# Two-layer transformer: gated window attention, then latent attention, with adaptive modulation

A Trainium2 kernel in Tile, and a series of changes to it. Each change is traced through the code, then its result is given.

The kernel emits its work from one Python queue: `step` runs weight pieces in order, while `pend` holds deferred work, such as transposes, that `run_due` emits by the model clock `clock[0]` and that `ensure`, `flush`, `pump` and `until` can emit earlier. Most large products are three matmuls over a high and a low part, such as `split` makes, accumulated in PSUM tiles of tags `mm` and `s`; tag `tp` takes mostly transposes. Layer 0 builds queries, keys and values over five groups of input rows, runs window attention per head pair, gates it and projects it into `x1`; layer 1 does the same with latent projections and writes `out`. Tile derives the semaphores from tile accesses and gives each tile a slot of its tag at its first write, so slot counts and emission order decide whether the schedule can finish.

## The inputs

The reference program's inputs, by name, type and shape:

~~~text
x: float32 [1, 256, 2048]
c: float32 [1, 2048]
ctx: float32 [1, 256, 2048]
c_ctx: float32 [2048]
norm_g: float32 [2, 2048]
ada_w: float32 [2, 2048, 6144]
ada_b: float32 [2, 6144]
swa_w_in: float32 [1, 2048, 5120]
swa_q_g: float32 [1, 128]
swa_k_g: float32 [1, 128]
swa_sink: float32 [1, 16]
swa_w_out: float32 [1, 2048, 2048]
mla_w_in: float32 [1, 2048, 2880]
mla_qa_g: float32 [1, 512]
mla_kva_g: float32 [1, 256]
mla_w_qb: float32 [1, 512, 3072]
mla_w_kvb: float32 [1, 256, 4096]
mla_qn_nope_g: float32 [1, 128]
mla_qn_pe_g: float32 [1, 64]
mla_kn_nope_g: float32 [1, 128]
mla_kn_pe_g: float32 [1, 64]
mla_w_out: float32 [1, 2048, 2048]
hyena_w_in: float32 [0, 2048, 8192]
hyena_conv_w: float32 [0, 3, 6144]
hyena_conv_b: float32 [0, 6144]
hyena_f_w1: float32 [0, 33, 64]
hyena_f_b1: float32 [0, 64]
hyena_f_w2: float32 [0, 64, 64]
hyena_f_b2: float32 [0, 64]
hyena_f_freq: float32 [0, 2, 64]
hyena_f_w3: float32 [0, 64, 8192]
hyena_skip: float32 [0, 2, 2048]
hyena_w_out: float32 [0, 2048, 2048]
diff_w_in: float32 [0, 2048, 8192]
diff_q_g: float32 [0, 128]
diff_k_g: float32 [0, 128]
diff_lq1: float32 [0, 128]
diff_lk1: float32 [0, 128]
diff_lq2: float32 [0, 128]
diff_lk2: float32 [0, 128]
diff_subln_g: float32 [0, 256]
diff_w_out: float32 [0, 2048, 2048]
~~~

## The kernel

This version passes the check below. Parts that the changes do not touch are left out, as marked.

~~~python
import numpy as np
from contextlib import ExitStack
import concourse.bacc as bacc
import concourse.bass as bass
import concourse.tile as tile
from concourse import mybir
from concourse.bass_utils import run_bass_kernel_spmd
from concourse._compat import with_exitstack
F32 = mybir.dt.float32
F32R = mybir.dt.float32r
BF16 = mybir.dt.bfloat16
AF = mybir.ActivationFunctionType
ALU = mybir.AluOpType
AX = mybir.AxisListType.X
PSUM = bass.MemoryType.PSUM
P = 128
KT = 16
D = 2048
NX = 256
NT = 512
HQ = 16
EPS = 1e-6
GROUPS = [(0, 1), (1, 2), (3, 3), (6, 4), (10, 6)]
BATCHES = [(0, 1), (1, 2), (3, 1), (4, 2), (6, 4), (10, 4), (14, 2)]
KEEP = 3
EARLY = 3
LAT_PREP, LAT_T, LAT_M, LAT_KV, LAT_Q = 11.0, 7.0, 3.5, 7.0, 9.0
PAIR, PAIR_LAST, PER_M = 36.4, 27.0, 16.0
def _ada_shape(b):
    m = -(-2 * b // 4)
    return m, 2 * b // m, 2 * b * P, KT * 2 * b * P // 512
def _win_pieces():
    out = []
    for k0, nk in GROUPS:
        for c in range(6):
            for u in range(0, nk, 2):
                out.append((k0 + u, min(2, nk - u), c))
    return out
@with_exitstack
def tile_hybrid_two_layer(ctx: ExitStack, tc: tile.TileContext, a: dict):
    nc = tc.nc
    PE, V, S, G = nc.tensor, nc.vector, nc.scalar, nc.gpsimd
    cp = ctx.enter_context(tc.tile_pool(name="cp", bufs=1))
    hp = ctx.enter_context(tc.tile_pool(name="hp", bufs=32))
    ap_ = ctx.enter_context(tc.tile_pool(name="accp", bufs=24))
    bp = ctx.enter_context(tc.tile_pool(name="bp", bufs=8))
    wp = ctx.enter_context(tc.tile_pool(name="wp", bufs=4))
    sp = ctx.enter_context(tc.tile_pool(name="sp", bufs=2))
    pm = ctx.enter_context(tc.tile_pool(name="pm", bufs=4, space=PSUM))
    pt_ = ctx.enter_context(tc.tile_pool(name="ptp", bufs=2, space=PSUM))
    ps_ = ctx.enter_context(tc.tile_pool(name="psp", bufs=2, space=PSUM))
    uid = [0]
    def nm(s):
        uid[0] += 1
        return f"{s}{uid[0]}"
    def const(name, shape, dt=F32):
        t = cp.tile(shape, dt, tag=name, name=name)
        nc.sync.dma_start(t, a[name])
        return t
    def tmp():
        return sp.tile([P, 512], F32, tag="t2k", name=nm("t"), bufs=4)
    def small(n, tag):
        return sp.tile([P, n], F32, tag=tag, name=nm(tag), bufs=6)
    def mmps():
        return pm.tile([P, 512], F32, tag="mm", name=nm("mm"))
    def tpps():
        return pt_.tile([P, 512], F32, tag="tp", name=nm("tp"))
    def sps():
        return ps_.tile([P, 512], F32, tag="s", name=nm("s"))
    def htile():
        return hp.tile([P, 512], F32R, tag="h", name=nm("h"))
    def atile(dt=F32):
        return ap_.tile([P, 512], dt, tag="acc", name=nm("acc"))
    def ktile(dt=F32R):
        return bp.tile([P, 512], dt, tag="k", name=nm("k"))
    def qtile(dt=F32R):
        return bp.tile([P, 512], dt, tag="q", name=nm("q"), bufs=4)
    def ntile(dt=F32):
        return sp.tile([P, 256], dt, tag="kn", name=nm("kn"), bufs=3)
    def f(t):
        return t.bitcast(F32)
    def split(src, hi, lo):
        S.copy(hi, src)
        V.tensor_tensor(lo, src, f(hi), op=ALU.subtract)
    clock = [0.0]
    pend = []
    queue = []
    head = [0]
    done = set()
    cur = [None]
    AHEAD_DMA, AHEAD_SPLIT, AHEAD_K = 3, 1, 5
    def mm(ps, l, r, start, stop, **k):
        PE.matmul(ps, lhsT=l, rhs=r, start=start, stop=stop, **k)
        n = 1
        for d in r.shape[1:]:
            n *= d
        clock[0] += (n / 2400.0 + 0.003) * (4 if l.dtype == F32 else 1)
    def mm3(ps, lh, ll, rh, rl, first, last):
        mm(ps, lh, rh, first, False)
        mm(ps, lh, rl, False, False)
        mm(ps, ll, rh, False, last)
    def tr(dst, src):
        PE.transpose(dst, src, ident)
        clock[0] += 0.109
    def defer(us, fn, key=None):
        pend.append((clock[0] + us, fn, key))
    def run_due():
        while True:
            due = [e for e in pend if e[0] <= clock[0]]
            if not due:
                return
            e = min(due, key=lambda x: x[0])
            pend.remove(e)
            e[1]()
    def ensure(key):
        for e in [x for x in pend if x[2] == key]:
            if e in pend:
                pend.remove(e)
                e[1]()
    def flush():
        while pend:
            e = min(pend, key=lambda x: x[0])
            pend.remove(e)
            e[1]()
    def piece(src, n, gen, split_it=True, key=None):
        queue.append(dict(src=src, n=n, gen=gen, split=split_it, key=key))
    def call(fn, key=None):
        queue.append(dict(src=None, gen=fn, key=key))
    def ahead():
# ... lines 130 to 132 left out
        for j in range(i, min(len(queue), i + 40)):
# ... lines 134 to 137 left out
            if "raw" not in t and n[kind] <= wk[kind]:
                if kind == "w":
                    t["raw"] = wp.tile([P, 1024], F32, tag="raw", name=nm("raw"))
# ... lines 141 to 145 left out
        for j in range(i, min(len(queue), i + 40)):
# ... lines 147 to 151 left out
            if "w" not in t:
                c = t["n"]
                hi = wp.tile([P, 1024], F32R, tag="whi", name=nm("whi"), bufs=2)
                lo = wp.tile([P, 1024], F32R, tag="wlo", name=nm("wlo"), bufs=2)
# ... lines 156 to 158 left out
    def step():
        if cur[0] is None:
            if head[0] >= len(queue):
                return False
            t = queue[head[0]]
            if t.get("wait") and t["wait"] not in done:
                return False
            ahead()
# ... lines 167 to 182 left out
        return True
    def pump(end):
        while clock[0] < end:
            run_due()
            if clock[0] >= end:
                break
            if not step():
                if not pend:
                    break
                e = min(pend, key=lambda x: x[0])
                pend.remove(e)
                e[1]()
    def until(key):
        while key not in done:
            run_due()
            if not step():
                if not pend:
                    raise AssertionError(key)
                e = min(pend, key=lambda x: x[0])
                pend.remove(e)
                e[1]()
    def rsq(dst, src, n, eps):
        V.tensor_scalar(dst, src, eps, None, ALU.add)
        G.tensor_tensor(dst, dst, mhalf[:, :n], op=ALU.pow)
    mhalf = cp.tile([P, 16], F32, tag="mhalf", name="mhalf")
    V.memset(mhalf, -0.5)
    ones = cp.tile([P, P], F32, tag="ones", name="ones")
# ... lines 210 to 212 left out
    sil = cp.tile([P, KT, 32], F32, tag="sil", name="sil")
# ... lines 214 to 236 left out
    ada = [cp.tile([P, 2, 48], F32, tag=f"ada{i}", name=f"ada{i}") for i in range(2)]
    def ada_finish(ps, layer, cols, m, then):
# ... lines 239 to 242 left out
        V.tensor_copy(sb[:np_, :m * P], ps[:np_, :m * P])
        def later():
            tp = tpps()
            for i in range(m):
                tr(tp[:, i * P:(i + 1) * P], sb[:, i * P:(i + 1) * P])
            tpv = tp.rearrange("p (i c) -> p c i", c=P)
            for j, cs in enumerate(cols):
                i = 0
                while i < len(cs):
                    e = i + 1
                    while e < len(cs) and cs[e] == cs[e - 1] + 1:
                        e += 1
                    c0, n = cs[i], e - i
                    V.tensor_tensor(ada[layer][:, :, c0:c0 + n], tpv[:, 32 * j:32 * j + 2, i:e],
                                    adab[:, layer, c0:c0 + n].unsqueeze(1).to_broadcast([P, 2, n]),
                                    op=ALU.add)
                    i = e
            then()
# ... lines 261 to 266 left out
    def mm_ada(ps, ck, j, w, n):
        mm(ps[32 * j:32 * j + 32, :n], sil[:, ck, :], w, ck == 0, ck == KT - 1,
           tile_position=(0, 32 * j))
        clock[0] -= 0.75 * (n / 600.0)
    def ada_first_tasks(bi):
# ... lines 272 to 277 left out
        def gen(q):
            def g(w):
                if q == 0:
                    box["ps"] = sps()
                for u in range(512 // n):
                    ck, j = divmod(q * (512 // n) + u, ng)
                    mm_ada(box["ps"], ck, j, w[:, u * n:(u + 1) * n], n)
                yield
            return g
        for q in range(npc):
            src = a["ada0"][off + q * P * 512:off + (q + 1) * P * 512].rearrange("(p n) -> p n", p=P)
            out.append(dict(src=src, n=512, gen=gen(q), split=False, key=None, kind="k"))
        def fin():
            cols = []
            for j in range(ng):
                cols.append([k0 + nt if nt < b else 16 + k0 + nt - b
                             for nt in range(j * m, (j + 1) * m)])
            defer(1.5, ada_finish(box["ps"], 0, cols, m, lambda: ada_g(0, k0, b)), ("ada0", bi))
        out.append(dict(src=None, gen=fin, key=None))
        return out
    def ada_rest_tasks(bi, psf):
        layer = 0 if bi == 0 else 1
        off = 32 if bi in (0, 3) else (0 if bi == 1 else 16)
        box = {}
        out = []
        def gen(ck, hf):
            def g(w):
                if ck == 0 and hf == 0:
                    box["ps"] = psf()
                for jj in range(2):
                    mm_ada(box["ps"], ck, hf * 2 + jj, w[:, jj * 512:(jj + 1) * 512], 512)
                yield
            return g
        for ck in range(KT):
            for hf in range(2):
                out.append(dict(src=a["ada1"][bi, ck, hf], n=1024, gen=gen(ck, hf), split=False,
                                key=None))
        def fin():
            cols = [[off + 4 * j + i for i in range(4)] for j in range(4)]
            then = (lambda: ada_g(1, 0, KT)) if bi == 2 else (lambda: None)
            defer(1.5, ada_finish(box["ps"], layer, cols, 4, then), ("ada1", bi))
        out.append(dict(src=None, gen=fin, key=("adarest", bi)))
        return out
    def merge(main, side):
        out, k = [], 0
        for i, t in enumerate(main):
            out.append(t)
            want = (i + 1) * len(side) // len(main)
            while k < want:
                out.append(side[k])
                k += 1
        return out
    def rms_bcast(sq, t0, nt, then, wait=1.5):
        tp = tpps()
        for t in range(nt):
            sl = slice((t0 + t) * P, (t0 + t + 1) * P)
            mm(tp[:, t:t + 1], sq[:, sl], ones[:, 0:1], True, True)
        r = small(4, "rr")
        V.tensor_scalar(r[:, :nt], tp[:, 0:nt], 1.0 / D, EPS, ALU.mult, ALU.add)
        G.tensor_tensor(r[:, :nt], r[:, :nt], mhalf[:, :nt], op=ALU.pow)
        dg = tmp()
        V.tensor_tensor(dg[:, :nt * P].rearrange("p (t c) -> p t c", t=nt),
                        ident.unsqueeze(1).to_broadcast([P, nt, P]),
                        r[:, :nt].unsqueeze(2).to_broadcast([P, nt, P]), op=ALU.mult)
        def later():
            rp = tpps()
            mm(rp[:, :nt * P], ones, dg[:, :nt * P], True, True)
            rb = qtile(F32)
            S.copy(rb[:, :nt * P], rp[:, :nt * P])
            then(rb)
        defer(wait, later, "rms")
    def norm_mod(dst_hi, dst_lo, src, rb, layer, v, kt):
        t = tmp()[:, :NX]
# ... lines 351 to 368 left out
    def qkv_piece(gi, k0, nk, kt0, n, c):
        def g(wh, wl):
            if kt0 == k0:
                cps[c] = [mmps() for _ in range(4)]
            for u in range(n):
                kt = kt0 + u
                hh, hl = h[kt]
                ws = slice(u * 512, (u + 1) * 512)
                for t in range(4):
                    ts_ = slice(t * P, (t + 1) * P)
                    mm3(cps[c][t], hh[:, ts_], hl[:, ts_], wh[:, ws], wl[:, ws],
                        kt == k0, kt == k0 + nk - 1)
                    yield
        return g
    def qkv_evac(gi, c):
        def g():
            for t in range(4):
                if gi == 0:
                    acc[c, t] = atile()
                    S.copy(acc[c, t], cps[c][t])
                else:
                    V.tensor_tensor(acc[c, t], acc[c, t], cps[c][t], op=ALU.add)
                if gi == len(GROUPS) - 1 and c >= 2:
                    d = tc.dram_tile([P, 512], F32, name=nm("spill"))
                    nc.sync.dma_start(d, acc[c, t])
                    acc[c, t] = d
            if gi == len(GROUPS) - 1 and c == 0:
                swa_kv(0)
            if gi == len(GROUPS) - 1 and 2 <= c:
                swa_q(0, c - 2)
# ... lines 399 to 402 left out
            def g(w, kt=kt):
                make_h0(kt, w)
                return
                yield
            out.append(dict(src=a["xT"][:, kt, :], n=512, gen=g, split=False, key=None, kind="k"))
        return out
    def force(bi):
        return dict(src=None, gen=lambda: ensure(("ada0", bi)), key=None)
# ... lines 411 to 413 left out
    nsink = cp.tile([P, HQ], F32, tag="nsink", name="nsink")
    V.tensor_scalar(nsink, sinkb, -1.0, None, ALU.mult)
    masks = const("masks", [P, 3, P], BF16)
    def rope_table(name, src, g, dim):
        qr = dim // 4
        t = cp.tile([P, 2, 2, dim], F32, tag=name, name=name)
# ... lines 420 to 449 left out
    def sumsq(src, nh, dim, dst, scale):
        scr = tmp()
        for j in range(nh):
            S.activation(scr[:, :dim], src[:, j * dim:(j + 1) * dim], AF.Square, scale=scale,
                         accum_out=dst[:, j:j + 1])
    def pv_t(pa, nk):
        out = []
        for kp in range(nk // 2):
            tp = tpps()
            for u in range(2):
                for w in range(2):
                    tr(tp[:, (u * 2 + w) * P:(u * 2 + w + 1) * P],
                       pa[w][:, (2 * kp + u) * P:(2 * kp + u + 1) * P])
            ph = sp.tile([P, 512], F32R, tag="pth", name=nm("pth"), bufs=2)
            pl = sp.tile([P, 512], F32R, tag="ptl", name=nm("ptl"), bufs=2)
            split(tp, ph, pl)
            out.append((ph, pl))
        return out
    def pv_m(pts, vs, ops):
        nk = 2 * len(pts)
        for kp, (ph, pl) in enumerate(pts):
            for u in range(2):
                kk = 2 * kp + u
                vh, vl = vs(kk)
                sl = slice(u * 256, (u + 1) * 256)
                mm3(ops, vh, vl, ph[:, sl], pl[:, sl], kk == 0, kk == nk - 1)
    kT, vt, kvacc, qT, sg = {}, {}, {}, {}, {}
    def reload(c, t):
        t2 = atile()
        nc.sync.dma_start(t2, acc[c, t])
        return t2
    def swa_kv(g):
# ... lines 482 to 503 left out
        for t in range(4):
            ts_ = slice(t * P, (t + 1) * P)
            split(kvacc[t][:, gv], vh[:, ts_], vl[:, ts_])
        def later():
            tp = tpps()
            for t in range(4):
                ts_ = slice(t * P, (t + 1) * P)
                tr(tp[:, ts_], kn[:, ts_])
            split(tp, kh, kl)
# ... lines 513 to 515 left out
    def swa_q(p, t):
        g, pr = divmod(p, 2)
        cs = slice(pr * 256, (pr + 1) * 256)
        if g == 0:
            q = acc[1, t][:, cs]
        else:
            q = ntile()
            nc.sync.dma_start(q, acc[(2, 4, 5)[g - 1], t][:, cs])
        ss = small(4, "ss")
        sumsq(q, 2, P, ss, P ** -0.5)
        rq = sp.tile([P, 2], F32, tag="rq", name=nm("rq"), bufs=6)
        V.tensor_scalar(rq, ss[:, :2], float(P), EPS * P, ALU.mult, ALU.add)
        G.tensor_tensor(rq, rq, mhalf[:, :2], op=ALU.pow)
        if t < 2:
            src = tmp()
            rope(src, src[:, 256:], q, tabs["q"], t, 2, P)
        else:
            src = q
        qt = qtile()
        def later():
            tp = tpps()[:, :256]
            for j in range(2):
                tr(tp[:, j * P:(j + 1) * P], src[:, j * P:(j + 1) * P])
            qh, ql = qt[:, :256], qt[:, 256:]
            if t < 2:
                split(tp, qh, ql)
            else:
                S.activation(qh, tp, AF.Copy, scale=gcol[:, 0:1])
                V.scalar_tensor_tensor(ql, tp, gcol[:, 0:1], f(qh), op0=ALU.mult, op1=ALU.subtract)
        defer(LAT_PREP, later, ("q", p, t))
        qT[p, t] = (qt, rq)
    def swa_unit(p, t):
# ... lines 548 to 553 left out
        st = sp.tile([P, 5, 2], F32, tag="st", name=nm("st"), bufs=6)
        pa = []
        for j in range(2):
# ... lines 557 to 568 left out
            pp = sp.tile([P, 512], F32, tag="p", name=nm("p"), bufs=3)
# ... lines 570 to 579 left out
        def later_t():
            pts = pv_t(pa, nk)
            def later_m():
                o = mmps()
                k0 = 0 if t < 2 else 2
                pv_m(pts, lambda kk: (vh[:, (k0 + kk) * P:(k0 + kk + 1) * P],
                                      vl[:, (k0 + kk) * P:(k0 + kk + 1) * P]), o[:, :256])
                for j in range(2):
                    hd = 2 * p + j
                    ts_ = slice(t * P, (t + 1) * P)
                    V.scalar_tensor_tensor(sg[hd][:, ts_], o[:, j * P:(j + 1) * P], 0.5,
                                           sg[hd][:, ts_], op0=ALU.mult, op1=ALU.mult)
            defer(LAT_M, later_m, ("m", p, t))
        defer(LAT_T, later_t, ("t", p, t))
    def gate_tasks(wsrc, hd, n, dst):
        box = {}
        out = []
        def gen(hf):
            def g(wh, wl):
                if hf == 0:
                    box["ps"] = mmps()
                ps = box["ps"]
                for u in range(8):
                    kt = hf * 8 + u
                    us = slice(u * P, (u + 1) * P)
                    hh, hl = h[kt] if n == NT else (h1[0][kt][:, :NX], h1[0][kt][:, NX:])
                    mm3(ps[:, :n], wh[:, us], wl[:, us], hh, hl, kt == 0, kt == KT - 1)
                    yield
            return g
        for hf in range(2):
            out.append(dict(src=wsrc[hd, hf], n=1024, gen=gen(hf), split=True, key=None))
        def fin():
            d = dst()
            ps = box["ps"]
            th = tmp()
            S.activation(th[:, :n], ps[:, :n], AF.Tanh, scale=0.5)
            V.scalar_tensor_tensor(d, th[:, :n], 1.0, ps[:, :n], op0=ALU.add, op1=ALU.mult)
        out.append(dict(src=None, gen=fin, key=("gate", n, hd)))
        return out
    def swa_gate_tasks(hd):
        def dst():
            sg[hd] = atile()
            return sg[hd]
        return gate_tasks(a["wgate"], hd, NT, dst)
    queue.extend(ada_first_tasks(0))
    queue.append(force(0))
    call(lambda: make_h0(0, xk[0]))
    pi = 0
    wins = _win_pieces()
    woff = 0
    for gi, (k0, nk) in enumerate(GROUPS):
        main = []
        for c in range(6):
            while pi < len(wins) and wins[pi][2] == c and k0 <= wins[pi][0] < k0 + nk:
                kt0, n, _ = wins[pi]
                sz = P * n * 512
                src = a["win"][woff:woff + sz].rearrange("(p n) -> p n", p=P)
                main.append(dict(src=src, n=n * 512, gen=qkv_piece(gi, k0, nk, kt0, n, c), split=True,
                                 key=None))
                woff += sz
                pi += 1
            main.append(dict(src=None, gen=qkv_evac(gi, c), key=None))
        side = []
        if gi + 1 < len(GROUPS):
            n0, nn = GROUPS[gi + 1]
            for bi, (k1, b) in enumerate(BATCHES):
                if n0 <= k1 < n0 + nn:
                    side += ada_first_tasks(bi)
                    side.append(force(bi))
                    if k1 < KEEP:
                        for kt in range(k1, k1 + b):
                            side.append(dict(src=None, gen=lambda kt=kt: make_h0(kt, xk[kt]), key=None))
                    else:
                        side += x_tasks(k1, b)
        else:
            side = ada_rest_tasks(0, sps)
        if gi == 1:
            call(tables)
        queue.extend(merge(main, side))
    call(lambda: None, "qkv")
    gates = [t for hd in range(HQ) for t in swa_gate_tasks(hd)]
    queue.extend(merge(gates, ada_rest_tasks(1, mmps) + ada_rest_tasks(2, mmps)))
    o0 = [{}, {}]
    x1, x1d, rb1 = {}, {}, {}
    ssq1 = {}
    h1 = [{}, {}]
    def o0_split(v, hd):
        t = htile()
        split(sg[hd][:, v * NX:(v + 1) * NX], t[:, :NX], t[:, NX:])
        o0[v][hd] = t
    def out0_tasks(v, n, cuts=(0, 8, 16)):
        box = {}
        out = []
        def gen(ka, kb):
            def g(wh, wl):
                if ka == 0:
                    box["ps"] = mmps()
                for kt in range(ka, kb):
                    us = slice((kt - ka) * P, (kt - ka + 1) * P)
                    ot = o0[v][kt]
                    mm3(box["ps"][:, :NX], wh[:, us], wl[:, us], ot[:, :NX], ot[:, NX:],
                        kt == 0, kt == KT - 1)
                    if kt % 2 == 1:
                        yield
            return g
        for ka, kb in zip(cuts, cuts[1:]):
            hf, u = divmod(ka, 8)
            out.append(dict(src=a["wout"][n, hf][:, u * P:(u + kb - ka) * P], n=(kb - ka) * P,
                            gen=gen(ka, kb), split=True, key=None))
        def fin():
            if v == 0:
                x1[n] = atile()
            fin_half(n, v, box["ps"][:, :NX])
        out.append(dict(src=None, gen=fin, key=("x1", v, n)))
        return out
    def fin_half(n, v, ps):
        vs = slice(v * NX, (v + 1) * NX)
        xres = tmp()[:, :NX]
        nc.sync.dma_start(xres, a["xT"][:, n, vs])
        V.scalar_tensor_tensor(x1[n][:, vs], ps, ada[0][:, v, 32 + n:33 + n],
                               xres, op0=ALU.mult, op1=ALU.add)
        if v == 0:
            x1d[n] = tc.dram_tile([P, NX], F32, name=nm("x1d"))
            nc.sync.dma_start(x1d[n], x1[n][:, vs])
        if n == 0:
            ssq1[v] = atile()
            S.activation(ssq1[v][:, :NX], x1[n][:, vs], AF.Square)
        else:
            t = tmp()[:, :NX]
            S.activation(t, x1[n][:, vs], AF.Square)
            V.tensor_tensor(ssq1[v][:, :NX], ssq1[v][:, :NX], t, op=ALU.add)
        if n == KT - 1:
            def mk(rb):
                for kt in range(KT):
                    t = htile()
                    norm_mod(t[:, :NX], t[:, NX:], x1[kt][:, vs], rb[:, :NX], 1, v, kt)
                    h1[v][kt] = t
            defer(2.0, lambda: rms_bcast(ssq1[v], 0, 2, mk, 3.0), ("h1", v))
    out0 = [dict(src=None, gen=lambda: None, key=None, wait="o0a")]
    early = [out0_tasks(0, n, (0, 8, 12, 16)) for n in range(EARLY)]
    for t in early:
        out0 += t[:2]
    out0.append(dict(src=None, gen=lambda: None, key=None, wait="o0b"))
    for t in early:
        out0 += t[2:]
    for n in range(EARLY, KT):
        out0 += out0_tasks(0, n)
    out0.append(dict(src=None, gen=lambda: None, key=None, wait="o0c"))
    for n in range(KT):
        out0 += out0_tasks(1, n)
    queue.extend(out0)
    until("qkv")
    for p in range(8):
        for hd in (2 * p, 2 * p + 1):
            until(("gate", NT, hd))
        if p == 7:
            for hd in range(12):
                o0_split(0, hd)
            done.add("o0a")
        t_start = clock[0]
        for t in range(4):
            ensure(("q", p, t))
            if t == 0:
                ensure(("kv", p // 2))
            if p == 7 and t == 2:
                ensure(("t", 7, 1))
                pump(clock[0] + 3.0)
                ensure(("m", 7, 1))
                for hd in range(12, 16):
                    o0_split(0, hd)
                done.add("o0b")
            swa_unit(p, t)
            if p < 7:
                swa_q(p + 1, t)
            pump(t_start + (0.32, 0.64, 0.82, 1.0)[t] * (PAIR if p < 7 else PAIR_LAST))
            if t == 2 and p % 2 == 1 and p < 7:
                swa_kv(p // 2 + 1)
    flush()
    for hd in range(16):
        o0_split(1, hd)
    done.add("o0c")
    until(("x1", 0, KT - 1))
    until(("x1", 1, KT - 1))
    gb2 = [atile() for _ in range(2)]
    for i in range(2):
        nc.sync.dma_start(gb2[i], a["gb2"][:, i * 512:(i + 1) * 512])
    lat = {}
    def mwy_piece(pr):
        def g(wh, wl):
            if pr == 0:
                box["y"] = [mmps() for _ in range(2)]
            for u in range(2):
                kt = 2 * pr + u
                for t in range(2):
                    ht = h1[0][kt]
                    ts_ = slice(t * P, (t + 1) * P)
                    tl = slice(NX + t * P, NX + (t + 1) * P)
                    ws = slice(u * 512, (u + 1) * 512)
                    mm3(box["y"][t], ht[:, ts_], ht[:, tl], wh[:, ws], wl[:, ws],
                        kt == 0, kt == KT - 1)
                    yield
        return g
    def mwx_piece(pr):
        def g(wh, wl):
            if pr == 0:
                box["x"] = [sps() for _ in range(2)] + [mmps() for _ in range(2)]
            for u in range(2):
                kt = 2 * pr + u
                for t in range(4):
                    ht = h1[t // 2][kt]
                    ts_ = slice((t % 2) * P, (t % 2 + 1) * P)
                    tl = slice(NX + (t % 2) * P, NX + (t % 2 + 1) * P)
                    ws = slice(u * 320, (u + 1) * 320)
                    mm3(box["x"][t][:, :320], ht[:, ts_], ht[:, tl], wh[:, ws], wl[:, ws],
                        kt == 0, kt == KT - 1)
                    yield
        return g
    def lat_y():
        lat["cqT"] = [[htile() for _ in range(2)] for _ in range(2)]
        for t in range(2):
# ... lines 800 to 805 left out
            V.scalar_tensor_tensor(cq, ps, rr, gb2[0], op0=ALU.mult, op1=ALU.mult)
            def later(t=t, cq=cq):
                ts_ = slice(t * P, (t + 1) * P)
                tp = tpps()
                for w in range(4):
                    tr(tp[:, w * P:(w + 1) * P], cq[:, w * P:(w + 1) * P])
                for w in range(2):
                    vw = [lat["cqT"][i][w].rearrange("p (r c) -> p r c", r=2)[:, :, ts_]
                          for i in range(2)]
                    split(tp[:, w * 256:(w + 1) * 256].rearrange("p (r c) -> p r c", r=2), vw[0], vw[1])
            defer(4.0, later, "cq")
    def lat_x():
        lat["ckvT"] = [[htile() for _ in range(2)] for _ in range(2)]
        lat["kpe"] = [htile() for _ in range(2)]
        for t in range(4):
# ... lines 821 to 830 left out
            if t < 2:
                V.tensor_scalar(kq, ps[:, 256:320], rr[:, 1:2], None, ALU.mult)
                rope(kp, sc_, kq, tabs["k2"], t, 1, 64)
            else:
                V.scalar_tensor_tensor(kp, ps[:, 256:320], rr[:, 1:2], gb[:, 320:384],
                                       op0=ALU.mult, op1=ALU.mult)
            st2 = ntile(F32R)
            for w in range(2):
                S.copy(st2[:, w * 64:(w + 1) * 64], kp)
            for w in range(2):
                V.tensor_tensor(st2[:, 128 + w * 64:192 + w * 64], kp, f(st2[:, 0:64]),
                                op=ALU.subtract)
            def later(t=t, ck=ck, st2=st2):
                ts_ = slice(t * P, (t + 1) * P)
                tp = tpps()
                for w in range(2):
                    tr(tp[:, w * P:(w + 1) * P], ck[:, w * P:(w + 1) * P])
                for w in range(2):
                    tr(tp[:, (2 + w) * P:(3 + w) * P], f(st2[:, w * P:(w + 1) * P]))
                for w in range(2):
                    split(tp[:, w * P:(w + 1) * P], lat["ckvT"][0][w][:, ts_], lat["ckvT"][1][w][:, ts_])
                for w in range(2):
                    V.tensor_copy(lat["kpe"][w][:, ts_], tp[:, (2 + w) * P:(3 + w) * P])
            defer(3.0 + 1.5 * t, later, "ckv")
    SC = 192.0 ** -0.5
    kv1, q1, sg1, o1 = {}, {}, {}, {}
    def kv_task(p):
        def g(wh, wl):
            kt_ = ktile if p % 2 == 0 else (lambda: atile(F32R))
            kh, kl, vh, vl = [[kt_() for _ in range(2)] for _ in range(4)]
            kv1[p] = (kh, kl, vh, vl)
            ckvT = lat["ckvT"]
            for t in range(4):
                ts_ = slice(t * P, (t + 1) * P)
                ps = mmps()
                for kt in range(2):
                    ws = slice(kt * 512, (kt + 1) * 512)
                    mm3(ps, ckvT[0][kt][:, ts_], ckvT[1][kt][:, ts_], wh[:, ws], wl[:, ws],
                        kt == 0, kt == 1)
                ss = small(2, "ss2")
                sumsq(ps, 2, P, ss, P ** -0.5)
                rr = small(2, "rr2")
                rsq(rr, ss, 2, EPS)
                if t % 2 == 0:
                    kn = tmp()
                for j in range(2):
                    js = slice(j * P, (j + 1) * P)
                    kd = kn[:, j * 256 + (t % 2) * P:j * 256 + (t % 2 + 1) * P]
                    V.scalar_tensor_tensor(kd, ps[:, js], rr[:, j:j + 1], gb2[1][:, 384:512],
                                           op0=ALU.mult, op1=ALU.mult)
                vsl = slice((t % 2) * 256, (t % 2 + 1) * 256)
                split(ps[:, 256:], vh[t // 2][:, vsl], vl[t // 2][:, vsl])
                def later(kn=kn, th=t // 2):
                    tp = tpps()
                    for i in range(4):
                        tr(tp[:, i * P:(i + 1) * P], kn[:, i * P:(i + 1) * P])
                    for j in range(2):
                        hs = slice(th * 256, (th + 1) * 256)
                        split(tp[:, j * 256:(j + 1) * 256], kh[j][:, hs], kl[j][:, hs])
                if t % 2 == 1:
                    defer(LAT_KV, later, ("kv1", p))
                yield
        return g
    def q_task(p, hf):
        def g(wh, wl):
            if hf == 0:
                box["q"] = [mmps() for _ in range(2)]
            pss = box["q"]
            cqT = lat["cqT"]
            for u in range(2):
                kt = hf * 2 + u
                for t in range(2):
                    ws = slice(u * 384, (u + 1) * 384)
                    cs_ = slice((kt % 2) * NX + t * P, (kt % 2) * NX + (t + 1) * P)
                    mm3(pss[t][:, :384], cqT[0][kt // 2][:, cs_], cqT[1][kt // 2][:, cs_],
                        wh[:, ws], wl[:, ws], kt == 0, kt == 3)
                    yield
            if hf == 0:
                return
            qt_ = qtile if p % 2 == 0 else (lambda: atile(F32R))
            qh, ql, qp = [qt_().rearrange("p (j c) -> p j c", j=2) for _ in range(3)]
            q1[p] = (qh, ql, qp)
            for t in range(2):
                ts_ = slice(t * P, (t + 1) * P)
                ps = pss[t]
                ss = small(4, "ss")
                sumsq(ps, 2, P, ss[:, 0:2], P ** -0.5 / SC)
                sumsq(ps[:, 256:384], 2, 64, ss[:, 2:4], 0.125 / SC)
                rr = small(4, "rk")
                rsq(rr, ss, 4, EPS / (SC * SC))
                qn = tmp()
                for j in range(2):
                    js = slice(j * P, (j + 1) * P)
                    V.scalar_tensor_tensor(qn[:, js], ps[:, js], rr[:, j:j + 1], gb2[1][:, 256:384],
                                           op0=ALU.mult, op1=ALU.mult)
                qe = ntile()
                qr_, sc_ = qn[:, 256:384], qn[:, 384:512]
                V.tensor_tensor(qe[:, :128].rearrange("p (j c) -> p j c", j=2),
                                ps[:, 256:384].rearrange("p (j c) -> p j c", j=2),
                                rr[:, 2:4].unsqueeze(2).to_broadcast([P, 2, 64]), op=ALU.mult)
                rope(qr_, sc_, qe[:, :128], tabs["q2"], t, 2, 64)
                st2 = ntile(F32R)
                sv = st2.rearrange("p (j w c) -> p j w c", j=2, w=2)
                qv = qr_.rearrange("p (j c) -> p j c", j=2)
                S.copy(sv[:, :, 0, :], qv)
                V.tensor_tensor(sv[:, :, 1, :], qv, f(sv[:, :, 0, :]), op=ALU.subtract)
                def later(ts_=ts_, qn=qn, st2=st2):
                    tp = tpps()
                    for j in range(2):
                        js = slice(j * P, (j + 1) * P)
                        tr(tp[:, js], qn[:, js])
                    for j in range(2):
                        js = slice(j * P, (j + 1) * P)
                        tr(tp[:, 256 + j * P:256 + (j + 1) * P], f(st2[:, js]))
                    split(tp[:, :256].rearrange("p (j c) -> p j c", j=2), qh[:, :, ts_], ql[:, :, ts_])
                    V.tensor_copy(qp[:, :, ts_], tp[:, 256:].rearrange("p (j c) -> p j c", j=2))
                defer(LAT_Q + 1.5 * t, later, ("q1", p))
        return g
    def mla_gate_tasks(p, j):
        def dst():
            if j == 0:
                sg1[p] = atile().rearrange("p (j c) -> p j c", j=2)
            return sg1[p][:, j, :]
        return gate_tasks(a["mwg"], 2 * p + j, NX, dst)
    def mla_unit(p, j):
        kh, kl, vh, vl = kv1[p]
        qh, ql, qp = q1[p]
        st = sp.tile([P, 3, 2], F32, tag="st", name=nm("st"), bufs=6)
        pa = []
        for t in range(2):
            ts_ = slice(t * P, (t + 1) * P)
            s = sps()
            mm3(s, qh[:, j, ts_], ql[:, j, ts_], kh[j], kl[j], True, False)
            mm(s, qp[:, j, ts_], lat["kpe"][0], False, False)
            mm(s, qp[:, j, ts_], lat["kpe"][1], False, True)
            V.tensor_reduce(st[:, 0, t:t + 1], s, axis=AX, op=ALU.max, negate=True)
            pp = sp.tile([P, 512], F32, tag="p", name=nm("p"), bufs=3)
            S.activation(pp, s, AF.Exp, bias=st[:, 0, t:t + 1], accum_out=st[:, 1, t:t + 1])
            pa.append(pp)
        V.reciprocal(st[:, 2, :], st[:, 1, :])
        for t in range(2):
            V.tensor_scalar(pa[t], pa[t], st[:, 2, t:t + 1], None, ALU.mult)
        def vs(kk):
            sl = slice((kk % 2) * 256 + j * P, (kk % 2) * 256 + (j + 1) * P)
            return vh[kk // 2][:, sl], vl[kk // 2][:, sl]
        def later_t():
            pts = pv_t(pa, 4)
            def later_m():
                o = mmps()
                pv_m(pts, vs, o[:, :NX])
                V.scalar_tensor_tensor(sg1[p][:, j, :], o[:, :NX], 0.5, sg1[p][:, j, :],
                                       op0=ALU.mult, op1=ALU.mult)
                if j == 1:
                    done.add(("adone", p))
            defer(LAT_M, later_m, ("m1", p, j))
        defer(LAT_T, later_t, ("t1", p, j))
    for pr in range(8):
        piece(a["mwy"][pr], 1024, mwy_piece(pr))
    call(lat_y)
    call(lambda: ensure(("h1", 1)))
    call(lambda: ensure("rms"))
    for pr in range(8):
        piece(a["mwx"][pr], 640, mwx_piece(pr))
    call(lat_x)
    dq = mla_gate_tasks(0, 0) + mla_gate_tasks(0, 1)
    for p in range(8):
        if p == 0:
            dq.append(dict(src=None, gen=lambda: (ensure("cq"), ensure("ckv")), key=None))
        kvt = dict(src=a["wkvb"][p], n=1024, gen=kv_task(p), split=True, key=None)
        if p > 1:
            kvt["wait"] = ("adone", p - 2)
        dq.append(kvt)
        if p > 0:
            dq += mla_gate_tasks(p, 0)
        for hf in range(2):
            dq.append(dict(src=a["wqb"][p, hf], n=768, gen=q_task(p, hf), split=True, key=None))
        dq.append(dict(src=None, gen=lambda: None, key=("kvq", p)))
        if p > 0:
            dq += mla_gate_tasks(p, 1)
    queue.extend(merge(dq, ada_rest_tasks(3, mmps)))
    def out1_tasks(n):
        box = {}
        out = []
        def gen(hf):
            def g(wh, wl):
                if hf == 0:
                    box["ps"] = mmps()
                    box["x"] = tmp()
                    nc.sync.dma_start(box["x"][:, :NX], x1d[n])
                for u in range(8):
                    kt = hf * 8 + u
                    us = slice(u * P, (u + 1) * P)
                    oh, ol = o1[kt // 2]
                    mm3(box["ps"][:, :NX], wh[:, us], wl[:, us], oh[:, kt % 2, :], ol[:, kt % 2, :],
                        kt == 0, kt == KT - 1)
                    if u % 2 == 1:
                        yield
            return g
        for hf in range(2):
            out.append(dict(src=a["mwo"][n, hf], n=1024, gen=gen(hf), split=True, key=None))
        def fin():
            y = tmp()
            V.scalar_tensor_tensor(y[:, :NX], box["ps"][:, :NX], ada[1][:, 0, 32 + n:33 + n],
                                   box["x"][:, :NX], op0=ALU.mult, op1=ALU.add)
            nc.sync.dma_start(a["out"][n], y[:, :NX])
        out.append(dict(src=None, gen=fin, key=("out1", n)))
        return out
    queue.append(dict(src=None, gen=lambda: None, key=None, wait="o1"))
    for n in range(KT):
        queue.extend(out1_tasks(n))
    def o1_split(p):
        hi, lo = [htile().rearrange("p (j c) -> p j c", j=2) for _ in range(2)]
        split(sg1[p], hi, lo)
        o1[p] = (hi, lo)
    ensure(("h1", 0))
    ensure("rms")
    until(("kvq", 0))
    for p in range(8):
        until(("kvq", p))
        until(("gate", NX, 2 * p + 1))
        ensure(("kv1", p))
        ensure(("q1", p))
        for j in range(2):
            t_start = clock[0]
            mla_unit(p, j)
            if p < 7:
                pump(t_start + PER_M)
    flush()
    for p in range(8):
        o1_split(p)
    done.add("o1")
    until(("out1", KT - 1))
    flush()
def _tables(dim):
    n = NX
    rows = n // 64
    row = np.repeat(np.arange(rows, dtype=np.float32), 64)
    col = np.tile(np.arange(64, dtype=np.float32), rows)
    half = dim // 2
# ... lines 1070 to 1080 left out
def _cols(v):
    return np.asarray(v).reshape(-1, P).T
def _layout(i):
    C = np.ascontiguousarray
# ... lines 1085 to 1088 left out
    o["normg"] = C(np.stack([_cols(i["norm_g"][0]), _cols(i["norm_g"][1])], 1))
    xT = np.concatenate([i["x"][0].T, i["ctx"][0].T], 1)
    o["xT"] = C(xT.reshape(KT, P, NT).transpose(1, 0, 2))
    aw = i["ada_w"][0].reshape(KT, P, 48, P)
    parts = []
    for k0, b in BATCHES:
# ... lines 1095 to 1109 left out
    def stat(w):
        return C(w.reshape(2, 8, P, -1, P).transpose(3, 0, 2, 1, 4).reshape(-1, 2, P, 1024))
# ... lines 1112 to 1123 left out
    o["wkvb"] = C(kb.reshape(2, P, 8, 512).transpose(2, 1, 0, 3).reshape(8, P, 1024))
    def bc(*vs):
        return C(np.broadcast_to(np.concatenate(vs)[None], (P, sum(len(v) for v in vs))))
    o["gb"] = bc(i["swa_q_g"][0], i["swa_k_g"][0], i["mla_qn_pe_g"][0], i["mla_kn_pe_g"][0])
# ... lines 1128 to 1141 left out
def kernel(**inputs):
# ... lines 1143 to 1147 left out
    aps = {n: nc.dram_tensor(n, v.shape, mybir.dt.from_np(v.dtype), kind="ExternalInput").ap()
           for n, v in arrays.items()}
    aps["out"] = nc.dram_tensor("out", (KT, P, NX), F32, kind="ExternalOutput").ap()
# ... lines 1151 to 1159 left out
~~~

## The check

Each version is built for the chip and then run in the instruction-level simulator with its race detector on. The run must end, and the outputs must be finite and agree with the reference within bounds. A version can fail by a data race (a PSUM bank conflict among them), a semaphore race, a deadlock, NaN or inf, wrong values, a read of memory that it has not written, or a refusal by the build. The simulator fills memory that was never written with NaN and refuses most reads of bytes that still belong to an earlier tile. Tile gives a tile its slot at its first write; tiles of one tag take their slots in the order in which the code first writes them, while other ready work may be reordered; a deadlock over slots is found when the kernel is built.

## Change 1, to the kernel above

~~~diff
--- before.py
+++ after.py
@@ -22,10 +22,15 @@
 EPS = 1e-6
 GROUPS = [(0, 1), (1, 2), (3, 3), (6, 4), (10, 6)]
 BATCHES = [(0, 1), (1, 2), (3, 1), (4, 2), (6, 4), (10, 4), (14, 2)]
-KEEP = 3
+KEEP = 1
 EARLY = 3
+POOL = 0.375
+G0CUT = 10
+FIRST = 5
+EARLY1 = 3
+SIDE = 0.85
 LAT_PREP, LAT_T, LAT_M, LAT_KV, LAT_Q = 11.0, 7.0, 3.5, 7.0, 9.0
-PAIR, PAIR_LAST, PER_M = 36.4, 27.0, 16.0
+PAIR, PAIR_LAST, PER_M, PER_ML = 36.4, 27.0, 16.0, 12.0
 def _ada_shape(b):
     m = -(-2 * b // 4)
     return m, 2 * b // m, 2 * b * P, KT * 2 * b * P // 512
@@ -47,8 +52,7 @@
     wp = ctx.enter_context(tc.tile_pool(name="wp", bufs=4))
     sp = ctx.enter_context(tc.tile_pool(name="sp", bufs=2))
     pm = ctx.enter_context(tc.tile_pool(name="pm", bufs=4, space=PSUM))
-    pt_ = ctx.enter_context(tc.tile_pool(name="ptp", bufs=2, space=PSUM))
-    ps_ = ctx.enter_context(tc.tile_pool(name="psp", bufs=2, space=PSUM))
+    ps_ = ctx.enter_context(tc.tile_pool(name="psp", bufs=4, space=PSUM))
     uid = [0]
     def nm(s):
         uid[0] += 1
@@ -64,7 +68,7 @@
     def mmps():
         return pm.tile([P, 512], F32, tag="mm", name=nm("mm"))
     def tpps():
-        return pt_.tile([P, 512], F32, tag="tp", name=nm("tp"))
+        return ps_.tile([P, 512], F32, tag="s", name=nm("tp"))
     def sps():
         return ps_.tile([P, 512], F32, tag="s", name=nm("s"))
     def htile():
~~~

The change lowers `KEEP` to 1, adds several constants, and draws `tpps` tiles from the same four-slot PSUM tag `s` as `sps`. Two things are to be checked: whether tag `s` always frees a slot for the next `tpps` tile while `ada_first_tasks` and `mwx_piece` hold accumulators, and whether `x_tasks` supplies `h[1]` and `h[2]` before `qkv_piece` reads them.

A `tpps` or `sps` tile is `[P, 512]` F32, one 2 KiB bank; the PSUM page of the Trainium skill gives eight banks per partition, and `mm` and `s` take four each. `ada_first_tasks` keeps one `sps` open. Its `fin` evaluates `ada_finish(box["ps"], ...)` at once, so `V.tensor_copy(sb[:np_, :m * P], ps[:np_, :m * P])` ends that use before the next batch opens another. `mwx_piece` keeps two `sps` from `pr == 0` until `lat_x`; the `"rms"` work is ensured before it, and deferred `"cq"` transposes take `tpps` meanwhile. `ada_rest_tasks(0, sps)` also keeps one, over group 4. At least two slots therefore stay free of these accumulators. A score tile of `mla_unit` comes after `lat_x` and is held until its `Exp` has a `p` slot; while one waits so, the `pv_t` that frees a `p` slot finds other slots of `s`. Each `tpps` tile is evacuated by the function that fills it, so `s` keeps moving.

Batch `(1, 2)` has `k1` = 1, and 1 < `KEEP` is now false, so group 0's `side` receives `x_tasks(1, 2)` after `force(bi)`. In `merge`, `want` equals `len(side)` at the last main task. Both tasks, which call `make_h0(kt, w)` for `kt` 1 and 2, therefore stand before every group 1 `qkv_piece`. `h[1]` and `h[2]` are supplied in time.

Verdict: it passes the check.

Result: the version passed the check.

## Change 2, to the kernel above

~~~diff
--- before.py
+++ after.py
@@ -23,7 +23,7 @@
 GROUPS = [(0, 1), (1, 2), (3, 3), (6, 4), (10, 6)]
 BATCHES = [(0, 1), (1, 2), (3, 1), (4, 2), (6, 4), (10, 4), (14, 2)]
 KEEP = 3
-EARLY = 3
+EARLY = 6
 LAT_PREP, LAT_T, LAT_M, LAT_KV, LAT_Q = 11.0, 7.0, 3.5, 7.0, 9.0
 PAIR, PAIR_LAST, PER_M = 36.4, 27.0, 16.0
 def _ada_shape(b):
~~~

The change raises `EARLY` from 3 to 6, so six layer-0 output columns are started ahead of the `o0b` wait. Two things are to be checked: whether the four `mm` slots suffice for every accumulator from `out0_tasks` and `later_m` open before `o0b`, and whether each early piece reads only `o0[0]` heads already written by `o0_split`.

Tag `mm` has four slots. `out0 += t[:2]` now queues six columns, each opening `box["ps"] = mmps()` and closing only in `t[2:]`, behind `o0b`. A column's first two pieces are 36 matmuls of 256 columns, 3.95 µs on `clock[0]`. Column 3 therefore opens after 11.8 µs of column work. The pumps of `p == 7` run to 17.28 µs and then 3.0 µs more, of which the attention work of units (7, 0) and (7, 1) and the rest of pair 6 take roughly 8 µs at most, so column 3 opens within them. Columns 0 to 3 thus hold every slot when `o = mmps()` of unit (7, 1) is reached.

That `o` waits for a slot. A slot needs a column's last piece, whose `kt` 14 and 15 read `o0[0][14]` and `o0[0][15]`. `o0_split` makes these from `sg[14]` and `sg[15]`, which `later_m` finishes by reading `o`. The circle is closed. Column 4's accumulator queues behind `o`, and its unread weights fill both `whi` slots, which stops `whi` and `raw` as well. Column 0's last weights come behind these, so six columns would stall even without `o`.

The early pieces cover `kt` 0 to 11, and `o0_split(0, hd)` runs for `range(12)` before `done.add("o0a")`, so that place holds. The build deadlocks on `mm`.

Verdict: it deadlocks.

Result: the version deadlocked.

~~~text
DeadlockException: Deadlock detected!
Tile mm1460_6832 (needed by I-6833, InstMatmult from kernel.py::93) is waiting for a slot of tag 'mm' of pool 'pm' (bufs=4); all of that tag's slots are held by mm1417_6566, mm1424_6615, mm1442_6707, mm1450_6771.
Tile whi1480_6938 (needed by I-6940, InstTensorCopy from kernel.py::83) is waiting for a slot of tag 'whi' of pool 'wp' (bufs=2); all of that tag's slots are held by whi1458_6816, whi1476_6907.
Tile raw1510_7069 (needed by I-7070, InstDMACopy from kernel.py::143) is waiting for a slot of tag 'raw' of pool 'wp' (bufs=4); all of that tag's slots are held by raw1457_6814, raw1475_6905, raw1479_6936, raw1506_7038.
If the tiles on a line above must be live at the same time, raise bufs= for their tag or give some of them another tag.
[cut]
~~~

## Change 3, to the kernel above

~~~diff
--- before.py
+++ after.py
@@ -659,38 +659,42 @@
     call(lambda: None, "qkv")
     gates = [t for hd in range(HQ) for t in swa_gate_tasks(hd)]
     queue.extend(merge(gates, ada_rest_tasks(1, mmps) + ada_rest_tasks(2, mmps)))
-    o0 = [{}, {}]
+    o0 = {}
     x1, x1d, rb1 = {}, {}, {}
     ssq1 = {}
     h1 = [{}, {}]
-    def o0_split(v, hd):
-        t = htile()
-        split(sg[hd][:, v * NX:(v + 1) * NX], t[:, :NX], t[:, NX:])
-        o0[v][hd] = t
-    def out0_tasks(v, n, cuts=(0, 8, 16)):
+    def o0_split(hd):
+        hi, lo = htile(), htile()
+        split(sg[hd], hi, lo)
+        o0[hd] = (hi, lo)
+    def out0_tasks(vv, n):
         box = {}
         out = []
-        def gen(ka, kb):
+        w = NX * len(vv)
+        def gen(hf):
             def g(wh, wl):
-                if ka == 0:
+                if hf == 0:
                     box["ps"] = mmps()
-                for kt in range(ka, kb):
-                    us = slice((kt - ka) * P, (kt - ka + 1) * P)
-                    ot = o0[v][kt]
-                    mm3(box["ps"][:, :NX], wh[:, us], wl[:, us], ot[:, :NX], ot[:, NX:],
-                        kt == 0, kt == KT - 1)
-                    if kt % 2 == 1:
+                for u in range(8):
+                    kt = hf * 8 + u
+                    us = slice(u * P, (u + 1) * P)
+                    if len(vv) == 2:
+                        oh, ol = o0[kt]
+                    else:
+                        vs = slice(vv[0] * NX, (vv[0] + 1) * NX)
+                        oh, ol = o0[kt][0][:, vs], o0[kt][1][:, vs]
+                    mm3(box["ps"][:, :w], wh[:, us], wl[:, us], oh, ol, kt == 0, kt == KT - 1)
+                    if u % 2 == 1:
                         yield
             return g
-        for ka, kb in zip(cuts, cuts[1:]):
-            hf, u = divmod(ka, 8)
-            out.append(dict(src=a["wout"][n, hf][:, u * P:(u + kb - ka) * P], n=(kb - ka) * P,
-                            gen=gen(ka, kb), split=True, key=None))
+        for hf in range(2):
+            out.append(dict(src=a["wout"][n, hf], n=1024, gen=gen(hf), split=True, key=None))
         def fin():
-            if v == 0:
+            if 0 in vv:
                 x1[n] = atile()
-            fin_half(n, v, box["ps"][:, :NX])
-        out.append(dict(src=None, gen=fin, key=("x1", v, n)))
+            for i, v in enumerate(vv):
+                fin_half(n, v, box["ps"][:, i * NX:(i + 1) * NX])
+        out.append(dict(src=None, gen=fin, key=("x1", vv[-1], n)))
         return out
     def fin_half(n, v, ps):
         vs = slice(v * NX, (v + 1) * NX)
@@ -716,38 +720,28 @@
                     h1[v][kt] = t
             defer(2.0, lambda: rms_bcast(ssq1[v], 0, 2, mk, 3.0), ("h1", v))
     out0 = [dict(src=None, gen=lambda: None, key=None, wait="o0a")]
-    early = [out0_tasks(0, n, (0, 8, 12, 16)) for n in range(EARLY)]
-    for t in early:
-        out0 += t[:2]
+    early = [out0_tasks((0, 1), n) for n in range(EARLY)]
+    out0 += [t[0] for t in early]
     out0.append(dict(src=None, gen=lambda: None, key=None, wait="o0b"))
     for t in early:
-        out0 += t[2:]
-    for n in range(EARLY, KT):
-        out0 += out0_tasks(0, n)
-    out0.append(dict(src=None, gen=lambda: None, key=None, wait="o0c"))
-    for n in range(KT):
-        out0 += out0_tasks(1, n)
+        out0 += t[1:]
+    for v in range(2):
+        for n in range(EARLY, KT):
+            out0 += out0_tasks((v,), n)
     queue.extend(out0)
     until("qkv")
     for p in range(8):
         for hd in (2 * p, 2 * p + 1):
             until(("gate", NT, hd))
         if p == 7:
-            for hd in range(12):
-                o0_split(0, hd)
+            for hd in range(8):
+                o0_split(hd)
             done.add("o0a")
         t_start = clock[0]
         for t in range(4):
             ensure(("q", p, t))
             if t == 0:
                 ensure(("kv", p // 2))
-            if p == 7 and t == 2:
-                ensure(("t", 7, 1))
-                pump(clock[0] + 3.0)
-                ensure(("m", 7, 1))
-                for hd in range(12, 16):
-                    o0_split(0, hd)
-                done.add("o0b")
             swa_unit(p, t)
             if p < 7:
                 swa_q(p + 1, t)
@@ -755,9 +749,9 @@
             if t == 2 and p % 2 == 1 and p < 7:
                 swa_kv(p // 2 + 1)
     flush()
-    for hd in range(16):
-        o0_split(1, hd)
-    done.add("o0c")
+    for hd in range(8, 16):
+        o0_split(hd)
+    done.add("o0b")
     until(("x1", 0, KT - 1))
     until(("x1", 1, KT - 1))
     gb2 = [atile() for _ in range(2)]
~~~

The change splits each head at full width into two `htile`s and computes the early output columns for both halves in one accumulation. Two things are to be checked: whether pieces emitted before `o0b` read only heads 0 to 7 of `o0`, and whether `mk` can obtain `h` and `t2k` slots without blocking the `v = 1` tasks that still read `o0`.

`out0 += [t[0] for t in early]` queues only half `hf` 0, so `kt` runs 0 to 7, and `o0_split(hd)` for `range(8)` precedes `done.add("o0a")`. The first place holds.

Sixteen heads at two `htile`s each fill all 32 `h` slots. Every pair is read by each `v = 1` column up to `n` = 15, since `vs` only slices the shared tiles. After the last `v = 0` column, `fin_half` defers `rms_bcast` by 2.0 µs and that defers `mk` by 3.0 µs, while a column costs 5.26 µs. `mk` is thus emitted early in the thirteen `v = 1` columns.

Its first `htile` waits for an `h` slot. Its `norm_mod` calls take `t = tmp()[:, :NX]`, and four of them fill `t2k` while their outputs have nowhere to go. The next `fin_half` asks for `xres = tmp()[:, :NX]` behind them, so its `ps` is not evacuated. Four such accumulators fill `mm`, the fifth column cannot start, and the `o0` tiles keep their last readers waiting. The circle `h`, `t2k`, `mm`, `h` is a deadlock.

Verdict: it deadlocks.

Result: the version deadlocked.

~~~text
DeadlockException: Deadlock detected!
Tile h1671_7989 (needed by I-7992, InstActivation from kernel.py::353) is waiting for a slot of tag 'h' of pool 'hp' (bufs=32); all of that tag's slots are held by h1400_6505, h1401_6506, h1402_6509, h1403_6510, h1404_6513, h1405_6514, h1406_6517, h1407_6518, h1408_6521, h1409_6522, h1410_6525, h1411_6526, h1412_6529, h1413_6530, h1414_6533, h1415_6534, h1467_6822, h1468_6823, h1469_6826, h1470_6827, h1471_6830, h1472_6831, h1473_6834, h1474_6835, h1475_6838, h1476_6839, h1477_6842, h1478_6843, h1479_6846, h1480_6847, h1481_6850, h1482_6851.
Tile t1680_8010 (needed by I-8011, InstTensorScalarPtr from kernel.py::352) is waiting for a slot of tag 't2k' of pool 'sp' (bufs=4); all of that tag's slots are held by t1672_7990, t1674_7995, t1676_8000, t1678_8005.
[cut]
~~~

## Change 4, to the kernel above

~~~diff
--- before.py
+++ after.py
@@ -1000,13 +1000,11 @@
         if p > 1:
             kvt["wait"] = ("adone", p - 2)
         dq.append(kvt)
-        if p > 0:
-            dq += mla_gate_tasks(p, 0)
         for hf in range(2):
             dq.append(dict(src=a["wqb"][p, hf], n=768, gen=q_task(p, hf), split=True, key=None))
         dq.append(dict(src=None, gen=lambda: None, key=("kvq", p)))
         if p > 0:
-            dq += mla_gate_tasks(p, 1)
+            dq += mla_gate_tasks(p, 0) + mla_gate_tasks(p, 1)
     queue.extend(merge(dq, ada_rest_tasks(3, mmps)))
     def out1_tasks(n):
         box = {}
@@ -1051,10 +1049,9 @@
         ensure(("kv1", p))
         ensure(("q1", p))
         for j in range(2):
-            t_start = clock[0]
             mla_unit(p, j)
             if p < 7:
-                pump(t_start + PER_M)
+                pump(PER_M)
     flush()
     for p in range(8):
         o1_split(p)
~~~

The change queues both `mla_gate_tasks` after the `kvq` marker and passes `PER_M` alone to `pump` as its end time. Two things are to be checked: whether the `until` calls still emit all work each `mla_unit` needs, including `kv_task` behind `adone`, and whether three `p` slots serve two successive `mla_unit` calls with `later_t` still pending.

`clock[0]` is far beyond 16.0 here: the 32 half columns of `out0_tasks` alone charge about 168 µs. `pump(PER_M)` therefore returns at its first test, and the `until` calls do the emitting. `until(("kvq", p))` passes `kv_task` and both `q_task` pieces; `until(("gate", NX, 2 * p + 1))` passes both gates, the one that makes `sg1[p]` first; the two `ensure` calls emit the transposes. When `kv_task(p)` stands behind `("adone", p - 2)`, `step` returns False and `until` pops `pend`. Unit `(p - 2, 1)` was emitted earlier, so its `later_t` and then its `later_m` come out and add the key. All inputs of each unit are emitted.

A unit takes two `p` tiles, so the second tile of unit `(p, 1)` waits for one of unit `(p, 0)`. Those two are last read by the transposes of `pv_t` in the earlier `later_t`. They need the normalised `pa` of unit 0 and slots of `tp`, `pth` and `ptl`, but no `p` slot. The `pth` and `ptl` slots return through `later_m` of the unit before, which needs an `mm` slot and no `p` slot either. Ready work may pass the waiting `Exp`, so the slot comes free.

Verdict: it passes the check.

Result: the version passed the check.

## Change 5, to the kernel above

~~~diff
--- before.py
+++ after.py
@@ -871,24 +871,21 @@
                 sumsq(ps, 2, P, ss, P ** -0.5)
                 rr = small(2, "rr2")
                 rsq(rr, ss, 2, EPS)
-                if t % 2 == 0:
-                    kn = tmp()
+                kn = ntile()
                 for j in range(2):
                     js = slice(j * P, (j + 1) * P)
-                    kd = kn[:, j * 256 + (t % 2) * P:j * 256 + (t % 2 + 1) * P]
-                    V.scalar_tensor_tensor(kd, ps[:, js], rr[:, j:j + 1], gb2[1][:, 384:512],
+                    V.scalar_tensor_tensor(kn[:, js], ps[:, js], rr[:, j:j + 1], gb2[1][:, 384:512],
                                            op0=ALU.mult, op1=ALU.mult)
                 vsl = slice((t % 2) * 256, (t % 2 + 1) * 256)
                 split(ps[:, 256:], vh[t // 2][:, vsl], vl[t // 2][:, vsl])
-                def later(kn=kn, th=t // 2):
+                def later(kn=kn, ts_=ts_):
                     tp = tpps()
-                    for i in range(4):
-                        tr(tp[:, i * P:(i + 1) * P], kn[:, i * P:(i + 1) * P])
                     for j in range(2):
-                        hs = slice(th * 256, (th + 1) * 256)
-                        split(tp[:, j * 256:(j + 1) * 256], kh[j][:, hs], kl[j][:, hs])
-                if t % 2 == 1:
-                    defer(LAT_KV, later, ("kv1", p))
+                        js = slice(j * P, (j + 1) * P)
+                        tr(tp[:, js], kn[:, js])
+                    for j in range(2):
+                        split(tp[:, j * P:(j + 1) * P], kh[j][:, ts_], kl[j][:, ts_])
+                defer(LAT_KV, later, ("kv1", p))
                 yield
         return g
     def q_task(p, hf):
~~~

The change gives each of the four blocks in `kv_task` its own `ntile` for `kn` and its own deferred transpose and split. Two things are to be checked: whether the three `kn` slots can serve four such tiles and those of `q_task` while `later` is pending, and whether the four `later` calls fill all of `kh` and `kl` before `mla_unit` reads them.

A block of `kv_task` charges six matmuls of 512 columns, 1.3 µs, while `LAT_KV` is 7.0 µs, so all four `kn` tiles can be requested before the first `later` is emitted. The fourth then finds three slots held. The holder of block 0 is freed by its own `later`, which needs a `tp` slot and makes the first writes to `kh` and `kl`, whose slots come from work emitted before this task; it requests no `kn` tile and reads nothing of block 3. It can run past the waiting block, and the slot returns. In `q_task`, `qe` is read only inside its block and `st2` is freed by a `later` that also requests no `kn` tile. Every wait on `kn` therefore ends.

Each `later` binds its own `kn` and `ts_`. It transposes head `j` from `kn[:, js]`, exactly where the multiply wrote it, into `kh[j][:, ts_]` and `kl[j][:, ts_]`. Four blocks of 128 cover all 512 columns. All four carry the key `("kv1", p)`, and `ensure(("kv1", p))` emits every pending one ahead of `mla_unit`, so the keys are complete when read.

Verdict: it passes the check.

Result: the version passed the check.

## Change 6, on top of change 5

~~~diff
--- before.py
+++ after.py
@@ -871,10 +871,12 @@
                 sumsq(ps, 2, P, ss, P ** -0.5)
                 rr = small(2, "rr2")
                 rsq(rr, ss, 2, EPS)
-                kn = ntile()
+                if t % 2 == 0:
+                    kn = tmp()
                 for j in range(2):
                     js = slice(j * P, (j + 1) * P)
-                    V.scalar_tensor_tensor(kn[:, js], ps[:, js], rr[:, j:j + 1], gb2[1][:, 384:512],
+                    kd = kn[:, j * 256 + (t % 2) * P:j * 256 + (t % 2 + 1) * P]
+                    V.scalar_tensor_tensor(kd, ps[:, js], rr[:, j:j + 1], gb2[1][:, 384:512],
                                            op0=ALU.mult, op1=ALU.mult)
                 vsl = slice((t % 2) * 256, (t % 2 + 1) * 256)
                 split(ps[:, 256:], vh[t // 2][:, vsl], vl[t // 2][:, vsl])
~~~

The change stores normalised keys of two blocks in one `tmp` tile, at columns given by `kd`, and keeps the per-block `later`. Two things are to be checked: whether each `later` transposes from `kn[:, js]` exactly the columns that `kd` wrote for that head and block, and whether the `t2k` slots suffice while `kn` stays live across two blocks.

`kd` starts at `j * 256 + (t % 2) * P`. In one tile, columns 0 to 127 hold head 0 of the even block, 128 to 255 head 0 of the odd block, 256 to 383 head 1 of the even block, and 384 to 511 head 1 of the odd block. Each `later` still uses `js = slice(j * P, (j + 1) * P)`, so `tr(tp[:, js], kn[:, js])` reads 0 to 127 for `j` = 0 and 128 to 255 for `j` = 1. `kh[0]` receives the even block of head 0 at both positions, and `kh[1]` receives the odd block of head 0 at both. No transpose touches columns 256 to 511, so head 1's keys are never used.

The two `kn` tiles of a task take two of four `t2k` slots. Their `later` calls need a `tp` slot and no `t2k` slot, so the scratch tiles of `sumsq` proceed. Both blocks are emitted 1.3 µs apart, inside the 7.0 µs delay, so every column read has been written and stays finite. The scores are simply formed from wrong keys, and the output is wrong.

Verdict: it gives wrong values.

Result: the version gave wrong values.

~~~text
output 0 (1, 256, 2048): relative error 8.664e-01 (under 2e-2 is asked for); farthest at (0, 230, 902): -119.0995101928711 for 106.34434509277344
~~~

## Change 7, to the kernel above

~~~diff
--- before.py
+++ after.py
@@ -867,6 +867,11 @@
                     ws = slice(kt * 512, (kt + 1) * 512)
                     mm3(ps, ckvT[0][kt][:, ts_], ckvT[1][kt][:, ts_], wh[:, ws], wl[:, ws],
                         kt == 0, kt == 1)
+                vsl = slice((t % 2) * 256, (t % 2 + 1) * 256)
+                split(ps[:, 256:], vh[t // 2][:, vsl], vl[t // 2][:, vsl])
+                kc = ntile()
+                S.copy(kc, ps[:, :256])
+                ps = kc
                 ss = small(2, "ss2")
                 sumsq(ps, 2, P, ss, P ** -0.5)
                 rr = small(2, "rr2")
@@ -878,8 +883,6 @@
                     kd = kn[:, j * 256 + (t % 2) * P:j * 256 + (t % 2 + 1) * P]
                     V.scalar_tensor_tensor(kd, ps[:, js], rr[:, j:j + 1], gb2[1][:, 384:512],
                                            op0=ALU.mult, op1=ALU.mult)
-                vsl = slice((t % 2) * 256, (t % 2 + 1) * 256)
-                split(ps[:, 256:], vh[t // 2][:, vsl], vl[t // 2][:, vsl])
                 def later(kn=kn, th=t // 2):
                     tp = tpps()
                     for i in range(4):
@@ -912,7 +915,8 @@
             q1[p] = (qh, ql, qp)
             for t in range(2):
                 ts_ = slice(t * P, (t + 1) * P)
-                ps = pss[t]
+                ps = tmp()
+                S.copy(ps[:, :384], pss[t][:, :384])
                 ss = small(4, "ss")
                 sumsq(ps, 2, P, ss[:, 0:2], P ** -0.5 / SC)
                 sumsq(ps[:, 256:384], 2, 64, ss[:, 2:4], 0.125 / SC)
@@ -976,6 +980,7 @@
         def later_t():
             pts = pv_t(pa, 4)
             def later_m():
+                until(("gate", NX, 2 * p + j))
                 o = mmps()
                 pv_m(pts, vs, o[:, :NX])
                 V.scalar_tensor_tensor(sg1[p][:, j, :], o[:, :NX], 0.5, sg1[p][:, j, :],
~~~

The change copies key and query projections from PSUM into SBUF before normalising, moves the value split earlier, and adds an `until` on the gate in `later_m`. Two things are to be checked: whether that `until` never re-enters `step` while its generator is running, and whether tags `kn` and `t2k` can hold the copies beside `st2`, `kn` and `qn` awaiting `later`.

`mla_unit(p, j)` is called only after `until(("gate", NX, 2 * p + 1))` has returned, and `mla_gate_tasks(p, 0)` stands before `mla_gate_tasks(p, 1)` in the queue. Both gate keys are in `done` before `later_t`, and hence `later_m`, is deferred. The new `until` tests `while key not in done` once and leaves, so `step` is never entered from it, whatever called `later_m`.

In tag `kn`, `kc` is read by `sumsq` and by the multiplies into `kd` of the same block, and nothing deferred holds it. Two `st2` tiles awaiting `later` leave one of three slots for `kc` or `qe`. In `t2k`, the query copy and `scr` also end inside their block, while `kn` and `qn` wait for a `later`. Those calls need `tp` slots and the key or query tiles, never `kn` or `t2k`, so they run past any block that waits and return the slots.

Columns agree too: `kc` holds 256, which `js` covers for two heads, and the query copy holds the 384 that are read. The value split reads `ps[:, 256:]` before `ps = kc`.

Verdict: it passes the check.

Result: the version passed the check.
